# A change to a kernel

A Trainium2 kernel in raw Bass. Each change is traced through the code before it is run; then its result is given, and at the end why.

## The inputs

From the reference program:

~~~python
D_MODEL = 2048
BATCH = 1
SEQ = 128
DEPTH = 2
DEC_BATCH = 1
DEC_SEQ = 128
PAST_LEN = 128
GRID_W = 64
HEAD_DIM = 128
N_Q_HEADS = D_MODEL // HEAD_DIM
N_KV_HEADS = 4
Q_PER_KV = N_Q_HEADS // N_KV_HEADS
ATTN_WIDTH = N_Q_HEADS * HEAD_DIM
KV_WIDTH = N_KV_HEADS * HEAD_DIM
WINDOW = 128
BLOCK = 128
ROPE_BASE = 10000.0
SSD_WIDTH = 2 * D_MODEL
SSD_HEADDIM = 64
N_SSD_HEADS = SSD_WIDTH // SSD_HEADDIM
D_STATE = 128
N_SSD_GROUPS = 8
HEADS_PER_GROUP = N_SSD_HEADS // N_SSD_GROUPS
SSD_CHUNK = 128
D_CONV = 5
BC_WIDTH = N_SSD_GROUPS * D_STATE
CONV_WIDTH = SSD_WIDTH + 2 * BC_WIDTH
EPS = 1e-6
IN_SPLITS = (ATTN_WIDTH, KV_WIDTH, KV_WIDTH, ATTN_WIDTH, CONV_WIDTH, SSD_WIDTH, N_SSD_HEADS, N_SSD_HEADS, D_MODEL, D_MODEL)
IN_WIDTH = 19584
kernel_name = 'bidir_ssd_swa_hybrid_dit_step'
~~~

The reference program's inputs, by name, type and shape:

~~~text
x_prompt: float32 [1, 128, 2048]
x_sample: float32 [1, 128, 2048]
c: float32 [1, 2048]
cache_k: float32 [1, 2, 128, 4, 128]
cache_v: float32 [1, 2, 128, 4, 128]
state_ssm_fwd: float32 [1, 2, 64, 64, 128]
state_ssm_bwd: float32 [1, 2, 64, 64, 128]
c_ctx: float32 [2048]
norm_g: float32 [2, 2048]
w_mod: float32 [2, 2048, 6144]
b_mod: float32 [2, 6144]
w_in: float32 [2, 2048, 19584]
conv_w: float32 [2, 5, 6144]
conv_b: float32 [2, 6144]
attn_sink: float32 [2, 16]
a_log_fwd: float32 [2, 64]
a_log_bwd: float32 [2, 64]
dt_bias_fwd: float32 [2, 64]
dt_bias_bwd: float32 [2, 64]
d_skip: float32 [2, 64]
ssd_norm_g: float32 [2, 4096]
w_pa: float32 [2, 2048, 2048]
w_ps: float32 [2, 4096, 2048]
w_out: float32 [2, 2048, 2048]
final_norm_g: float32 [2048]
~~~

## The kernel

This version passes the check below. Parts that the changes do not touch are left out, as marked.

~~~python
from contextlib import ExitStack
import concourse.bass as bass
from concourse import mybir
F32 = mybir.dt.float32
F32R = mybir.dt.float32r
ACT = mybir.ActivationFunctionType
ALU = mybir.AluOpType
AX_X = mybir.AxisListType.X
P = 128
D_MODEL = 2048
DEPTH = 2
TOK = 128
# ... lines 13 to 20 left out
HG = NH // NG
# ... lines 22 to 25 left out
SCALE = HEAD_DIM ** -0.5
N = 512
KT = D_MODEL // P
# ... lines 29 to 55 left out
SLOTS = 5
RING = 4
MOD_N = 1024
# ... lines 59 to 64 left out
    L, lc = divmod(c, CHUNKS)
# ... lines 66 to 71 left out
    after = {}
# ... lines 73 to 83 left out
def on_dve(m):
    q, kt = divmod(m, KT)
    return q == 11 or (kt % 3 != 2 and kt < 15 if q < 7 else kt % 2 == 0)
# ... lines 87 to 95 left out
    for at, n in counts:
# ... lines 97 to 140 left out
class Chain:
    def __init__(self, eng, sem):
        self.eng, self.sem, self.n = eng, sem, 0
    def link(self, ins):
        ins.then_inc(self.sem, 1)
        self.n += 1
        return self.n
    def wait(self, n=None):
# ... lines 149 to 154 left out
def layout(inputs):
# ... lines 156 to 166 left out
    shift, scale, gate = [w_mod[:, :, i * D_MODEL:(i + 1) * D_MODEL].reshape(DEPTH, D_MODEL, -1, n) for i, n in enumerate((N, N, MOD_N))]
    columns = np.concatenate([np.concatenate([shift, scale], axis=3), gate], axis=2)
    given["w_mod"] = columns.reshape(DEPTH, KT, P, 6, MOD_N).transpose(0, 3, 1, 2, 4)
    both = np.stack([given["state_ssm_fwd"][0], given["state_ssm_bwd"][0]], axis=1)
# ... lines 171 to 173 left out
def build(nc, a, o):
    with ExitStack() as ctx:
# ... lines 176 to 181 left out
        hT_h = sb("hT_h", [P, KT, 256], F32R)
        hT_l = sb("hT_l", [P, KT, 256], F32R)
# ... lines 184 to 200 left out
        def part(n, at=None):
# ... lines 202 to 219 left out
        h32 = [part(1024, 1024 * i) for i in range(4)]
# ... lines 221 to 223 left out
        xT = part(4096, 5376)
# ... lines 225 to 254 left out
        mcol = sb("mcol", [P, 2, 2, KT])
        SA = sb("SA", [P, NQ, NH])
# ... lines 257 to 262 left out
        PM = ctx.enter_context(nc.psum_tensor("PM", [P, 4, 512], F32))
# ... lines 264 to 275 left out
        S = {}
        def s_(name):
            if name not in S:
                S[name] = sem(name)
            return S[name]
# ... lines 281 to 301 left out
        def hi_half(act, c, i, n=N):
# ... lines 303 to 306 left out
            act.activation(w_h[:, k % RING, :, 0:n], half_raw(k, n), ACT.Copy).then_inc(hi_ready, 1)
        def lo_half(dve, c, i, n=N):
            k = K(c, i)
            dve.wait_ge(hi_ready, k + 1)
            dve.tensor_tensor(w_l[:, k % RING, :, 0:n], half_raw(k, n),
                              w_h[:, k % RING, :, 0:n].bitcast(F32), ALU.subtract).then_inc(lo_ready, 1)
        def mm_half(pe, c, i, kind, banks, hi, lo, last=7):
# ... lines 314 to 321 left out
            for kk in range(2):
                kt, wh = 2 * i + kk, w_h[:, k % RING, kk, :]
                if kind == "tok":
                    for s in range(2):
                        tk = slice(s * TOK, (s + 1) * TOK)
                        pe.matmul(tok_out(s), hi[:, kt, tk], wh, start=kt == 0, stop=False, skip_group_check=True)
                        pe.matmul(tok_out(s), lo[:, kt, tk], wh, start=False, stop=False, skip_group_check=True)
                else:
                    for t in range(tiles):
                        cs = slice(t * P, (t + 1) * P)
                        pe.matmul(ch_out(t), wh[:, cs], hi[:, kt], start=kt == 0 and t % 2 == 0, stop=False, skip_group_check=True)
                        pe.matmul(ch_out(t), wh[:, cs], lo[:, kt], start=False, stop=False, skip_group_check=True)
            pe.wait_ge(lo_ready, k + 1)
            for kk in range(2):
                kt, wl = 2 * i + kk, w_l[:, k % RING, kk, :]
                if kind == "tok":
                    for s in range(2):
                        mm = pe.matmul(tok_out(s), hi[:, kt, s * TOK:(s + 1) * TOK], wl, start=False, stop=kt == last_kt,
                                       skip_group_check=True)
                else:
                    for t in range(tiles):
                        mm = pe.matmul(ch_out(t), wl[:, t * P:(t + 1) * P], hi[:, kt], start=False, stop=kt == last_kt,
                                       skip_group_check=True)
            mm.then_inc(w_used, 1)
        def mod_tile(pe, m):
            q, kt = divmod(m, KT)
            first = kt == min(k % KT for k in PE_TILES if k // KT == q)
# ... lines 349 to 360 left out
            for j in range(4):
                mm = pe.matmul(A[32 * j:32 * j + 32, 3, 0:256], cond[:, kt, :], held[:, j * 256:(j + 1) * 256],
                               start=first, stop=kt == KT - 1, skip_group_check=True)
# ... lines 364 to 371 left out
        def tile_add(dve, m):
            q, kt = divmod(m, KT)
# ... lines 374 to 380 left out
            for s in range(2):
                acc, c = mod_sums(q, s), cond[:, kt, s:s + 1]
                if first:
                    ins = dve.tensor_scalar(acc, raw[:, n % SLOTS, :], c, None, ALU.mult)
                else:
                    ins = dve.scalar_tensor_tensor(out=acc, in0=raw[:, n % SLOTS, :], scalar=c, in1=acc, op0=ALU.mult, op1=ALU.add)
            ins.then_inc(mod_added, 1)
# ... lines 388 to 396 left out
        def mod_evac(act, q):
            if q < 4 or q == 10:
                act.wait_ge(mod_used, max(i for i, m in enumerate(PE_TILES) if m // KT == q) + 1)
            else:
                act.wait_ge(s_("mod_summed"), q - 3 - (q == 11))
            act.wait_ge(s_("modsb_read"), q)
            act.activation(modsb[:], A[:, 3, 0:256], ACT.Copy).then_inc(s_("mod_evac"), 1)
        def cols_out(q):
            return A[:, 0, 0:16] if q == 0 else A[:, 3, 256:272] if q < 4 else A[:, 2, 0:16]
        def mod_cols(pe, q):
            pe.wait_ge(s_("mod_evac"), q + 1)
            pe.wait_ge(s_("modsb_read"), q)
            for c in range(2):
                mm = pe.matmul(cols_out(q)[:, c * 8:(c + 1) * 8], modsb[:, c * P:(c + 1) * P], cst[:, K_MOD:K_MOD + 8],
                               start=c == 0, stop=True, skip_group_check=True)
            mm.then_inc(s_("mod_cols"), 1)
        def mod_scale(dve, ch, q, cols_done):
            layer, g = MOD_CHUNKS[q]
            dve.wait_ge(s_("mod_cols"), cols_done)
            ks = slice(4 * g, 4 * g + 4)
            for w in range(2):
                ins = dve.tensor_tensor(mcol[:, :, w, ks].rearrange("p s (j c) -> p c j s", c=2),
                                        cols_out(q).rearrange("p (c w j s) -> p w c j s", c=2, w=2, s=2)[:, w],
                                        modcol[:, layer, w, ks].rearrange("p (j c) -> p c j", c=2)
                                        .unsqueeze(3).to_broadcast([P, 2, 2, 2]), ALU.add)
            ins.then_inc(s_("modsb_read"), 1)
            dve.wait_ge(s_("modsb_read"), q + 1)
            ch.link(dve.scalar_tensor_tensor(out=mcol[:, :, 1, ks], in0=mcol[:, :, 1, ks], scalar=1.0,
# ... lines 425 to 430 stand in the diff
            dve.tensor_tensor(modg[:, half], modsb[:], gbias[:, half], ALU.add).then_inc(s_("modsb_read"), 1)
        def bank_wait(pe, par, use):
            pe.wait_ge(bank_free[par], use + 1)
        def chunk_done(eng, c, n=8):
            eng.wait_ge(w_used, K(c, n - 1) + 1)
        def wait_alone(eng, semaphore, value):
            eng.wait_ge(semaphore, value)
            eng.sem_inc(wait_passed, 1)
        def end_phase(eng):
            eng.drain().then_inc(phase_done[me[0]], 1)
        def after_phase(eng, L, idx):
            for e, semaphore in phase_done.items():
                if e != me[0]:
                    wait_alone(eng, semaphore, L * PHASES + idx + 1)
        def span(start, n):
            return slice(start, start + n) if isinstance(start, int) else bass.ds(start, n)
        def taps(j, tile):
            return chw[:, j * 48 + tile:j * 48 + tile + 1]
        def pair(par):
            return PM[:, 2 * par:2 * par + 2, :]
        def bc_banks(k):
            return (pair(1), pair(0), A[:, 1:3, :], pair(1))[k]
        def psum_sub(banks, t):
# ... lines 454 to 459 stand in the diff
            def load(src):
                n = at[0]
                at[0] += 1
                slot_free(sp, n)
                sp.dma_start(raw[:, n % SLOTS, 0:src.shape[-1]], src).then_inc(raw_loaded[n % SLOTS], DMA)
            def mod_words(m):
                L, col = MOD_CHUNKS[m // KT]
                return a["w_mod"][L, col, m % KT]
            def tile_to_z(m):
                if KT <= m < GROUP_TILES:
                    sp.wait_ge(mod_used, m - Z_SLOTS + 1)
                if FILLERS <= m < FILLERS + 8:
                    chunk_done(sp, PH_PA + 7)
                if m >= FILLERS + 8:
                    sp.wait_ge(mod_used, PE_TILES.index(m - 8) + 1)
                sp.dma_start(Zt[:, z_slot(m), :], mod_words(m)).then_inc(z_loaded[z_slot(m)], DMA)
            def half(L, c, i, w, block):
                load(w[L, block, i])
                k = K(c, i)
                if k in RAW_TILES:
                    load(mod_words(RAW_TILES[k]))
                for m in Z_LOAD.get(k, ()):
                    tile_to_z(m)
            def chunk(L, c, w, block, halves=8):
# ... lines 484 to 513 left out
            for t in range(2):
                cs = slice(768 * t, 768 * (t + 1))
# ... lines 516 to 523 left out
        def _(pe):
# ... lines 525 to 538 left out
                return pe.matmul(out, lhsT, rhs, start=start, stop=stop, skip_group_check=True)
            pe.wait_ge(s_("const_loaded"), DMA)
            pe.wait_ge(s_("c_loaded"), 2 * DMA)
            transpose(A[:, 0, 0:32], rows[0:32, 2]).then_inc(s_("c_T"), 1)
            pe.wait_ge(s_("mod_rows_loaded"), 4 * DMA)
            transpose(A[:, 1, 0:96], rows[0:96, 3]).then_inc(s_("mod_rows_T"), 1)
            end_phase(pe)
            pe.wait_ge(s_("cond_ready"), 1)
            def layer(L, more):
                base, ub = L * CHUNKS, L * USES
                def rows_T():
                    pe.wait_ge(s_("rows_loaded"), (L + 1) * 4 * DMA)
                    if L == 0:
                        pe.wait_ge(s_("modsb_read"), 4)
                    else:
                        pe.wait_ge(s_("mod_evac"), 11)
                    transpose(A[:, 3, 0:120], rows[0:120, 0])
                    transpose(A[:, 3, 120:240], rows[0:120, 1])
                    transpose(A[:, 3, 240:320], rows[0:80, 2]).then_inc(s_("rows_T"), 1)
                def x_T(q):
                    pe.wait_ge(s_("xn_ready"), L * 4 + q + 1)
                    if L == 0 and q == 2:
                        pe.wait_ge(s_("modcol_ready"), 1)
                    if L == 0 and q == 3:
                        pe.wait_ge(s_("xT_copied"), 2)
# ... lines 564 to 570 stand in the diff
                            mm = transpose(x_banks(q)[:, t // 2, (t % 2) * 256 + s * P:(t % 2) * 256 + (s + 1) * P],
                                           src[:, s, (4 * q + t) * P:(4 * q + t + 1) * P])
                    mm.then_inc(s_("xn_T"), 1)
                def dt_T():
                    pe.wait_ge(s_("dt_copied"), L + 1)
                    for s in range(2):
                        mm = transpose(A[:, 0, 256 + s * P:256 + (s + 1) * P], dtT[:, s * P:(s + 1) * P])
                    mm.then_inc(s_("dt_T"), 1)
                if L == 0:
                    for m in range(KT):
                        mod_tile(pe, m)
                        if m in (12, 13, 14):
                            x_T(m - 12)
                    mod_cols(pe, 0)
                    x_T(3)
                    for m in range(KT, KT + AHEAD):
                        mod_tile(pe, m)
                else:
                    gate = FILLERS
                    for m in range(8):
                        mod_tile(pe, gate + m)
                    for q in range(3):
                        x_T(q)
                        if q == 0:
                            for m in range(8, 10):
                                mod_tile(pe, gate + m)
# ... lines 597 to 609 stand in the diff
                        bank_wait(pe, 0, ub + U_BC)
                    mm_half(pe, c, i, "ch" if lc else "dt", bc_banks(lc - 1) if lc else A[:, 0:1, :], hT_h, hT_l)
                    if L == 0:
                        for m in Z_RUN.get(at, ()):
                            mod_tile(pe, m)
                        if at in (4, 12, 20):
                            mod_cols(pe, (4, 12, 20).index(at) + 1)
                    else:
                        if at == 1:
                            x_T(3)
                        if at < 3:
                            for m in range(10 + 2 * at, 12 + 2 * at):
                                mod_tile(pe, gate + m)
                    if at == 23:
                        rows_T()
                    if at == 27:
                        dt_T()
                end_phase(pe)
                end_phase(pe)
                def log_decays():
                    pe.wait_ge(s_("dA_ready"), L + 1)
                    pe.wait_ge(s_("chw_ready"), L + 1)
                    pe.wait_ge(s_("const_cast"), 1)
                    fp32(A[:, 3, 0:256].rearrange("p (d s n) -> p d s n", d=2, s=2)[:, 0], Umat, SA[:, 8:10, :], True)
                    fp32(A[:, 3, 0:256].rearrange("p (d s n) -> p d s n", d=2, s=2)[:, 1], Lmat, SA[:, 10:12, :], False)
# ... lines 635 to 640 left out
                halves(base + PH_BC + 3, "ch", 1, ub + U_BC + 1, hT_h, hT_l, {3: [log_decays]})
# ... lines 642 to 721 left out
                def ssd_body(g, steps):
                    halves(base + PH_SSD + g * 2, "ch", 0, ub + U_SSD + g, hT_h, hT_l, steps)
                    halves(base + PH_SSD + g * 2 + 1, "tok", 1, ub + U_SSD + g, hT_h, hT_l, steps, first=8)
# ... lines 725 to 730 left out
                def ps_body(j, steps):
                    halves(base + PH_PS + j * 3, "tok", 0, ub + U_PS + j, hT_h, hT_l, steps)
# ... lines 733 to 741 left out
                def k_T():
# ... lines 743 to 746 left out
                    for b, src in enumerate((kraw, qt[:, 1], qt[:, 0])):
                        for h in range(N_KV):
                            mm = transpose(A[:, b, h * P:(h + 1) * P], src[:, h * P:(h + 1) * P])
                    mm.then_inc(s_("k_T"), 1)
                halves(base + PH_KV, "tok", 0, ub + U_KV, hT_h, hT_l, {5: [lambda: mod_cols(pe, 6)]} if L == 0 else {})
                halves(base + PH_KV + 1, "tok", 1, ub + U_KV, hT_h, hT_l, {7: [k_T]})
# ... lines 753 to 787 left out
                def q_body(g, steps):
                    st = dict(steps)
                    st[13] = [lambda: q_scores(g)]
                    halves(base + PH_Q + g * 2, "tok", 0, ub + U_Q + g, hT_h, hT_l, st)
                    halves(base + PH_Q + g * 2 + 1, "ch", 1, ub + U_Q + g, hT_h, hT_l, st, first=8)
# ... lines 793 to 807 left out
                def pa_body(j, steps):
                    c = base + PH_PA + j * 2
                    halves(c, "tok", 0, ub + U_PA + j, hT_h, hT_l, steps)
# ... lines 811 to 842 left out
        def _(act):
            me[0] = "act"
            ch = Chain(act, act_chain)
            F = ACT
# ... lines 847 to 855 left out
            act.activation(cond[:, :, 0:2].rearrange("p k s -> p s k"), A[:, 0, 0:32].rearrange("p (s k) -> p s k", s=2), F.Silu)\
                .then_inc(s_("cond_ready"), 1)
            act.wait_ge(s_("mod_rows_T"), 1)
            act.activation(modcol[:].rearrange("p l w k -> p (l w k)"), A[:, 1, 0:96], F.Copy).then_inc(s_("modcol_ready"), 1)
            end_phase(act)
            def squares_x(j, x_chunks):
                act.wait_ge(s_("x_loaded"), 2 * DMA)
                if x_chunks:
                    act.wait_ge(s_("xnew"), x_chunks)
                for s in range(2):
                    if ch.n:
                        ch.wait()
                    ch.link(act.activation(sq_dump, x2[:, s, j * N:(j + 1) * N], F.Square, accum_out=ssx[:, s, j:j + 1]))
                if x_chunks > 4 and j < 3:
                    ch.wait()
                    act.sem_inc(s_("squared"), 1)
                if j == 3:
                    ch.wait()
                    act.sem_inc(s_("ss_ready"), 1)
                    ch.reset()
            def layer(L, more):
                base = L * CHUNKS
                def params():
                    act.wait_ge(s_("rows_T"), L + 1)
                    act.activation(chw[:], A[:, 3, 0:320], F.Copy).then_inc(s_("chw_ready"), 1)
# ... lines 881 to 889 stand in the diff
                        .then_inc(s_("xT_copied"), 1)
                def dt_copy():
                    chunk_done(act, base + PH_DT)
                    act.activation(dtT, A[:, 0, 0:256], F.Copy).then_inc(s_("dt_copied"), 1)
                def dt_exp():
                    act.wait_ge(s_("dt_abs"), L + 1)
                    act.activation(dte, dtd, F.Exp, scale=-1.0).then_inc(s_("dt_exp"), 1)
                def dt_ln():
                    act.wait_ge(s_("dt_u"), L + 1)
                    act.activation(dtv, dtu, F.Ln).then_inc(s_("dt_ln"), 1)
                def center(k):
                    chunk_done(act, base + PH_BC + k)
                    act.wait_ge(s_("chw_ready"), L + 1)
                    act.wait_ge(s_("conv_silu"), L * 12 + k)
                    if L and k == 0:
                        act.wait_ge(s_("x_stored"), L * 8 * DMA)
                    for t in range(4):
                        mm = act.activation(xc[:, t * 256:(t + 1) * 256].rearrange("p (s n) -> p s n", s=2),
                                            psum_sub(bc_banks(k), t), F.Identity,
                                            bias=taps(5, 32 + 4 * k + t), scale=taps(2, 32 + 4 * k + t))
                    mm.then_inc(s_("conv_center"), 1)
                def bc_silu(k):
                    act.wait_ge(s_("conv_done"), L * 12 + k + 1 + ONE)
                    act.activation(BC[:, 4 * k:4 * k + 4, :].rearrange("p t n -> p (t n)"), xc, F.Silu)\
                        .then_inc(s_("conv_silu"), 1)
                def H_hi():
                    act.wait_ge(s_("acsT_done"), L + 1)
                    act.activation(H[:].rearrange("p d s n -> p (d s n)"), A[:, 0, :], F.Copy).then_inc(s_("H_hi"), 1)
# ... lines 918 to 924 left out
                if L == 0:
# ... lines 926 to 933 left out
                    act.activation(sel[:], sel32, F.Copy).then_inc(s_("const_cast"), 1)
# ... lines 935 to 951 left out
                def cb_odd(q):
                    act.wait_ge(s_("cb_done"), L * NG + q + 1)
                    act.activation(BC[:, q, :], A[:, q % 4, 0:256], F.Copy)
                    act.activation(Bt(q), A[:, q % 4, 256:384], F.Copy).then_inc(s_("cb_odd"), 1)
# ... lines 956 to 960 left out
                def xt_evac(q):
# ... lines 962 to 964 left out
                    act.activation(xt[:], PM[:, 2:4, :], F.Copy).then_inc(s_("xt_ready"), 1)
                def exp(q, h):
# ... lines 967 to 971 left out
                    for d in range(2):
                        for s in range(2):
                            ins = act.activation(e[:, d, s, :], A[:, 2 + h % 2, (2 * d + s) * P:(2 * d + s + 1) * P],
                                                 F.Relu, scale=-1.0, bias=SA[:, 2 * d + s, q * HG + h:q * HG + h + 1])
                    ch.link(ins)
                    ch.wait()
                    act.activation(e, e, F.Exp, scale=-1.0).then_inc(s_("exp_done"), 1)
                def y_hi(q):
                    act.wait_ge(s_("yT_done"), L * NG + q + 1)
                    src = A[:, 0:2, :] if q == NG - 1 else PM[:, 2:4, :]
                    for t in range(4):
                        mm = act.activation(yT_h[:, q * 4 + t, :], src[:, t // 2, (t % 2) * 256:(t % 2 + 1) * 256], F.Copy,
                                            scale=chw[:, 288 + q * 4 + t:289 + q * 4 + t])
                    mm.then_inc(s_("y_hi"), 1)
                def stores(q):
                    act.wait_ge(s_("stf_done"), L * NG + q + 1)
                    act.activation(xw[:], A[:, 2:4, :], F.Copy).then_inc(s_("st_stored"), 1)
                def squares(q):
# ... lines 990 to 995 left out
                    act.activation(sm[:, 0, 0:2], ss[:], F.Copy).then_inc(s_("yss_ready"), 1)
# ... lines 997 to 1003 left out
                def conv(g):
# ... lines 1005 to 1009 left out
                    for t in range(4):
                        mm = act.activation(xc[:, t * 256:(t + 1) * 256].rearrange("p (s n) -> p s n", s=2),
                                            psum_sub(pair(0), t), F.Identity,
                                            bias=taps(5, 4 * g + t), scale=taps(2, 4 * g + t))
                    mm.then_inc(s_("conv_center"), 1)
                def silu(g):
                    act.wait_ge(s_("conv_done"), L * 12 + 4 + g + 1)
                    ins = act.activation(xc, xc, F.Silu)
                    ins.then_inc(s_("xc_ready"), 1)
                    act.wait_ge(s_("xc_ready"), L * NG + g + 1)
                    act.sem_inc(s_("conv_silu"), 1)
# ... lines 1021 to 1034 left out
                def sigmoid(c, use):
# ... lines 1036 to 1040 left out
                    act.sem_inc(bank_free[0], 1)
# ... lines 1042 to 1062 left out
                def k_evac():
                    after_phase(act, L, 5)
                    chunk_done(act, base + PH_KV)
                    act.activation(qt[:, 0], PM[:, 0], F.Copy).then_inc(s_("kc_ready"), 1)
                def kT_evac():
                    act.wait_ge(s_("k_T"), L + 1)
                    act.activation(kT[:].rearrange("p g b n -> p b g n"),
                                   A[:, 0:3, :].rearrange("p b (g n) -> p b g n", g=4), F.Copy).then_inc(s_("kT_ready"), 1)
                    chunk_done(act, base + PH_KV + 1)
                    act.wait_ge(s_("kv_loaded"), (L + 1) * 2 * DMA)
                    act.activation(vA[:, 2], PM[:, 2], F.Copy)
                    act.activation(vA[:, 1], PM[:, 3], F.Copy).then_inc(bank_free[1], 1)
# ... lines 1075 to 1079 left out
                def q_evac(g):
                    chunk_done(act, base + PH_Q + g * 2)
                    act.wait_ge(s_("q_T"), L * 4 + g + ONE)
                    act.activation(qt[:, 0], PM[:, 0], F.Copy).then_inc(s_("qc_ready"), 1)
                def qT_evac(g):
                    act.wait_ge(s_("q_T"), L * 4 + g + 1 + ONE)
                    act.wait_ge(s_("scores_done"), L * 4 + g + ONE)
                    act.activation(qT[:].rearrange("p s h n -> p s (h n)"), A[:, 0:2, :], F.Copy).then_inc(s_("qT_ready"), 1)
                def soft(g):
                    act.wait_ge(s_("nm_ready"), L * 4 + g + 1)
                    act.wait_ge(s_("p_T"), L * 4 + g + ONE)
                    for h in range(4):
                        act.activation(Pc[:, h], A[:, 2, h * P:(h + 1) * P], F.Exp, bias=sm[:, 1, h:h + 1], scale=SCALE,
                                       accum_out=sm[:, 2, h:h + 1])
                    for h in range(4):
                        act.activation(Pl[:, h], A[:, h // 2, (h % 2) * 256:(h % 2 + 1) * 256], F.Exp,
                                       bias=sm[:, 1, 4 + h:5 + h], scale=SCALE, accum_out=sm[:, 2, 4 + h:5 + h])
                    act.activation(sm[:, 4], sm[:, 3], F.Exp).then_inc(s_("exps_done"), 1)
                def attn_steps(q):
                    G = L * 4 + q
                    def pT_evac():
                        act.wait_ge(s_("p_T"), G + 1 + ONE)
                        act.activation(PT[:], A[:, 0:3, :], F.Copy).then_inc(s_("PT_ready"), 1)
# ... lines 1103 to 1105 left out
                    def a_hi():
                        act.wait_ge(s_("a_read"), G + 1 + ONE)
                        act.activation(aT_h[:, span(q * 4, 4), :],
                                       zaT.rearrange("p (k n) -> p k n", k=4), F.Copy).then_inc(s_("a_hi"), 1)
# ... lines 1110 to 1119 left out
                def m_hi(q):
                    act.wait_ge(s_("m_T"), L * 4 + q + 1 + ONE)
                    act.activation(mT_h[:, span(q * 4, 4), :],
                                   m_banks(q).rearrange("p b (k n) -> p (b k) n", k=2), F.Copy).then_inc(s_("m_hi"), 1)
# ... lines 1124 to 1157 left out
            for t in range(2):
                act.activation(x2[:, 1, 768 * t:768 * (t + 1)], x2[:, 1, 768 * t:768 * (t + 1)], F.Copy, scale=rstd[:, 1:2])\
                    .then_inc(s_("y_act"), 1)
        @block.vector
        def _(dve):
# ... lines 1163 to 1172 left out
            def tt(out, a_, b_, op):
                return dve.tensor_tensor(out, a_, b_, op)
            dve.sem_inc(bank_free[0], 1)
            dve.sem_inc(bank_free[1], 1)
# ... lines 1177 to 1183 left out
            def rope(src, out):
                x = src.rearrange("p (h c f w) -> p h c f w", h=4, c=2, f=2)
# ... lines 1186 to 1189 left out
                tt(ov, src.rearrange("p (h n) -> p h n", h=4),
                   cst[:, K_COS:K_COS + P].unsqueeze(1).to_broadcast([P, 4, P]), ALU.mult)
                for f in range(2):
                    for c in range(2):
                        k = tt(r[:, :, c, f], x[:, :, c, 1 - f],
                               sin[:, c, f].unsqueeze(1).to_broadcast([P, 4, 32]), ALU.mult)
                ch.link(k)
                ch.wait()
                return tt(out, out, rtmp, ALU.add)
            tap_done = {}
            def conv_taps(banks, tile, freed, which=(0, 1, 3, 4)):
# ... lines 1201 to 1204 left out
                for j in which:
                    d = j - 2
                    lo_, hi_ = max(0, -d), TOK - max(0, d)
                    for t, (acc, u) in enumerate(at):
# ... lines 1209 to 1211 left out
                        ins = dve.scalar_tensor_tensor(out=o_, in0=u[:, :, lo_ + d:hi_ + d], scalar=taps(j, tile + t),
                                                       in1=o_, op0=ALU.mult, op1=ALU.add)
                        if not (j == 4 and t == 3):
                            tap_done[t] = ch.link(ins)
                if which[-1] == 4:
                    ins.then_inc(freed, 1)
            def x_rstd(count):
                dve.wait_ge(s_("ss_ready"), count)
                ch.link(dve.tensor_reduce(rstd[:], ssx[:], AX_X, ALU.add))
                ch.wait()
                dve.tensor_scalar(rstd[:], rstd[:], 1.0 / D_MODEL, EPS, ALU.mult, ALU.add).then_inc(s_("mean_ready"), 1)
                dve.wait_ge(s_("rstd_ready"), count)
            def resid(L, j, par):
                if j == 0 and par == 0:
                    after_phase(dve, L, 8)
                chunk_done(dve, L * CHUNKS + PH_OUT + j * 2 + par)
                dve.wait_ge(s_(f"gb_loaded{par}"), (L * 2 + j + 1) * 4 * DMA)
                tt(gb[par][:], pair(par), gb[par][:], ALU.mult).then_inc(bank_free[par], 1)
                dve.wait_ge(bank_free[par], L * USES + U_OUT + j + 2)
                tt(x2[:, :, span(j * (2 * N) + par * N, N)], gb[par][:], xch[par][:], ALU.add).then_inc(s_("xnew"), 1)
            def layer(L, more):
                base, ub = L * CHUNKS, L * USES
                def norm_x(q):
                    cs = slice(q * N, (q + 1) * N)
                    for s in range(2):
                        ins = dve.tensor_scalar((xn if L else x2)[:, s, cs], x2[:, s, cs], rstd[:, s:s + 1], None, ALU.mult)
                    ins.then_inc(s_("xn_ready"), 1)
# ... lines 1239 to 1262 stand in the diff
                    ch.link(tt(z4, A[:, 0, 256:512].rearrange("p (s n) -> p s n", s=2),
                               dtb.unsqueeze(1).to_broadcast([P, 2, 2 * NH]), ALU.add))
                    ch.wait()
                    dve.scalar_tensor_tensor(out=dtd, in0=dtz, scalar=-1.0, in1=dtz, op0=ALU.mult, op1=ALU.max).then_inc(s_("dt_abs"), 1)
                def dt_u():
                    dve.wait_ge(s_("dt_exp"), L + 1)
                    dve.tensor_scalar(dtu, dte, 1.0, None, ALU.add).then_inc(s_("dt_u"), 1)
                def dt_end():
                    dve.wait_ge(s_("dt_u"), L + 1)
                    ch.link(dve.tensor_scalar(dtd, dtu, -1.0, None, ALU.add))
                    ch.wait()
                    ch.link(tt(dte, dte, dtd, ALU.subtract))
                    dve.wait_ge(s_("dt_ln"), L + 1)
                    ch.link(dve.reciprocal(dtu, dtu))
                    ch.wait()
                    ch.link(tt(dte, dte, dtu, ALU.mult))
                    ch.link(dve.scalar_tensor_tensor(out=dtz, in0=dtz, scalar=0.0, in1=dtv, op0=ALU.max, op1=ALU.add))
                    ch.wait()
                    dt_v = SA[:, 4:8, :].rearrange("p (d s) n -> p s d n", d=2)
                    ch.link(tt(dt_v, dte.rearrange("p (s d n) -> p s d n", s=2, d=2),
                               dtz.rearrange("p (s d n) -> p s d n", s=2, d=2), ALU.add))
                    ch.wait()
                    for d in range(2):
                        ins = tt(SA[:, 8 + 2 * d:10 + 2 * d, :], SA[:, 4 + 2 * d:6 + 2 * d, :],
                                 arow[:, d * NH:(d + 1) * NH].unsqueeze(1).to_broadcast([P, 2, NH]), ALU.mult)
                    ins.then_inc(s_("dA_ready"), 1)
                    end_phase(dve)
                    end_phase(dve)
                def conv_bc(k, half):
                    par, use = ((1, 0), (0, 0), (0, 1), (1, 1))[k]
                    if half == 0:
                        dve.wait_ge(s_("conv_center"), L * 12 + k + 1)
                    conv_taps(bc_banks(k), 32 + 4 * k, bank_free[par], ((0, 1), (3, 4))[half])
                    if half:
                        dve.wait_ge(bank_free[par], ub + U_BC + use + 2)
                        dve.sem_inc(s_("conv_done"), 1)
                def cumulative():
                    dve.wait_ge(s_("acs_ready"), L + 1)
                    ch.link(dve.tensor_copy(SA[:, 0:4, :].rearrange("p q n -> p (q n)"), A[:, 3, 0:256]))
                    ch.wait()
                    tt(SA[:, 12:14, :], A[:, 3, 256:384].rearrange("p (d n) -> p d n", d=2), SA[:, 0:4:2, :], ALU.subtract)\
                        .then_inc(s_("tail_ready"), 1)
                def H_lo():
                    dve.wait_ge(s_("H_hi"), L + 1)
                    Hl = H[64:128].rearrange("p d s n -> p (d s n)")
                    tt(Hl, A[64:128, 0, :], Hl.bitcast(F32), ALU.subtract).then_inc(s_("H_ready"), 1)
                def decay_dt():
                    dve.wait_ge(s_("ew_exp"), L + 1)
                    ch.link(tt(SA[:, 12:14, :], SA[:, 12:14, :], SA[:, 4:8:2, :], ALU.mult))
                st = {27: [params], 31: [dt_abs, lambda: conv_bc(0, 0)], 32: [dt_u, lambda: conv_bc(0, 1)], 33: [dt_end],
                      34: [lambda: conv_bc(1, 0)], 35: [lambda: conv_bc(1, 1)], 37: [lambda: conv_bc(2, 0)],
                      38: [lambda: conv_bc(2, 1)], 39: [H_lo, cumulative]}
                if L == 0:
                    x_rstd(1)
                    for q in range(4):
# ... lines 1318 to 1325 stand in the diff
                else:
                    def residual_done():
                        resid(L - 1, 1, 1)
                        end_phase(dve)
                    def first_h():
# ... lines 1331 to 1339 stand in the diff
                        h(3)
                    st[2] = [residual_done]
                    st[3] = [first_h]
                    for q in range(1, 4):
                        st[3 + q] = [lambda q=q: h_lo(q)]
                for at in range(8 * FIRST):
                    g, (lc, ii) = at // 8, divmod(at % 8, 2)
                    lo_half(dve, base + lc, 2 * g + ii, N if lc else 2 * NH)
                    for step in st.get(at, ()):
                        step()
                    if at == 8:
                        ch.reset()
                halves(base + PH_BC + 3, st, first=32)
                ch.reset()
                def cb_even(q):
                    dve.wait_ge(s_("cb_done"), L * NG + q + 1)
                    dve.tensor_copy(BC[:, q, :], A[:, q % 4, 0:256])
                    dve.tensor_copy(Bt(q), A[:, q % 4, 256:384]).then_inc(s_("cb_even"), 1)
                def masked(q):
                    if q == 0:
                        dve.wait_ge(s_("cb_even"), L * 4 + 4)
                        dve.wait_ge(s_("cb_odd"), L * 4 + 4)
                    for d, mask in enumerate((Umat, Lmat)):
                        ins = tt(CBm(q)[:, d], CB(q), mask.unsqueeze(1).to_broadcast([P, 2, P]), ALU.mult)
                    ch.link(ins)
                def M(q, h):
# ... lines 1366 to 1370 left out
                    ch.link(tt(ev, ev, SA[:, 4:8, q * HG + h].unsqueeze(2).to_broadcast([P, 4, P]), ALU.mult))
                    ch.wait()
                    ch.link(tt(e, e, CBm(q), ALU.mult))
                    ch.wait()
                    tt(e[:, 0], e[:, 0], e[:, 1], ALU.add).then_inc(s_("M_ready"), 1)
                def y_off(q):
                    dve.wait_ge(s_("yoff_done"), L * NG + q + 1)
                    hv = "p (h n) -> p h n"
                    for d, to in enumerate((yo, yo_b)):
                        ins = tt(to.rearrange(hv, h=HG), A[:, d, :].rearrange(hv, h=HG),
                                 SA[:, 14 + d, q * HG:(q + 1) * HG].unsqueeze(2).to_broadcast([P, HG, HP]), ALU.mult)
                    ins.then_inc(s_("yoff_read"), 1)
                    dve.wait_ge(s_("yoff_read"), L * NG + q + 1)
                    ch.link(tt(yo, yo, yo_b, ALU.add))
                def add_y(q):
# ... lines 1386 to 1388 left out
                    tt(y[:], y[:], A[:, 0:2, :], ALU.add).then_inc(s_("y_read"), 1)
                    dve.wait_ge(s_("y_read"), G + 1)
                    ch.link(tt(y[:, 1], y[:, 1], yo, ALU.add))
                    ch.wait()
                    dve.wait_ge(bank_free[1], ub + U_SSD + q + 2)
                    tt(y[:], y[:], zs[:], ALU.mult).then_inc(s_("yz_ready"), 1)
                def scale_y(q):
                    dve.wait_ge(s_("yrstd_ready"), L * NG + q + 1)
                    for s in range(2):
                        ins = dve.tensor_scalar(y[:, s], y[:, s], rstd[:, s:s + 1], None, ALU.mult)
                    ins.then_inc(s_("yn_ready"), 1)
                def y_lo(q):
                    dve.wait_ge(s_("y_hi"), L * NG + q + 1)
                    src = A[:, 0:2, :] if q == NG - 1 else PM[:, 2:4, :]
                    for t in range(4):
                        ins = dve.scalar_tensor_tensor(out=yT_l[:, q * 4 + t, :], in0=src[:, t // 2, (t % 2) * 256:(t % 2 + 1) * 256],
                                                       scalar=chw[:, 288 + q * 4 + t:289 + q * 4 + t],
                                                       in1=yT_h[:, q * 4 + t, :].bitcast(F32), op0=ALU.mult, op1=ALU.subtract)
                    ins.then_inc(s_("yT_read"), 1)
# ... lines 1408 to 1419 left out
                def conv_2(g):
                    conv_taps(pair(0), 4 * g, bank_free[0], (3, 4))
                    dve.wait_ge(bank_free[0], ub + U_SSD + g + 2)
                    dve.sem_inc(s_("conv_done"), 1)
# ... lines 1424 to 1435 left out
                def gate_s(q):
# ... lines 1437 to 1440 left out
                    ins = tt(x2[:, :, cs], PM[:, 2:4, :], sg[:], ALU.mult)
                    ins.then_inc(s_("sg_used"), 1)
                    dve.wait_ge(s_("sg_used"), L * 8 + q + 1 + ONE)
                    dve.sem_inc(bank_free[1], 1)
# ... lines 1445 to 1466 left out
                def k_rope():
# ... lines 1468 to 1472 left out
                    dve.sem_inc(bank_free[0], 1)
# ... lines 1474 to 1479 left out
                def q_rope(g):
# ... lines 1481 to 1487 left out
                    dve.sem_inc(bank_free[0], 1)
                def maxima(g):
# ... lines 1490 to 1497 left out
                    ch.link(dve.scalar_tensor_tensor(out=v(1), in0=v(0), scalar=SCALE, in1=sk, op0=ALU.mult, op1=ALU.max))
                    ch.wait()
                    ch.link(dve.tensor_scalar(sm[:, 1], sm[:, 1], -1.0, None, ALU.mult))
                    ch.wait()
                    tt(v(3), v(1), sk, ALU.add).then_inc(s_("nm_ready"), 1)
                def normalize(g):
                    G = L * 4 + g
                    dve.wait_ge(s_("exps_done"), G + 1)
                    ch.link(tt(sm[:, 5], sm[:, 2], sm[:, 4], ALU.add))
# ... lines 1507 to 1509 left out
                    tt(Pc[:], Pc[:], sm[:, 5, 0:4].unsqueeze(2).to_broadcast([P, 4, P]), ALU.mult)
                    tt(Pl[:], Pl[:], sm[:, 5, 4:8].unsqueeze(2).to_broadcast([P, 4, 256]), ALU.mult).then_inc(s_("p_ready"), 1)
                def attn_steps(q):
                    G = L * 4 + q
                    def a_mul():
# ... lines 1515 to 1517 left out
                        for s in range(2):
                            ins = tt(zv[:, :, s], A[:, 3 - s, :].rearrange("p (h n) -> p h n", h=4), zv[:, :, s], ALU.mult)
                        ins.then_inc(s_("a_read"), 1)
                        dve.wait_ge(s_("a_hi"), G + 1)
                        sl = span(q * 4, 4)
                        tt(aT_l[:, sl, :], zaT.rearrange("p (k n) -> p k n", k=4), aT_h[:, sl, :].bitcast(F32), ALU.subtract)\
# ... lines 1524 to 1535 left out
                def gain(j):
                    dve.wait_ge(s_("fng_loaded"), DMA)
                    dve.wait_ge(s_("squared"), j + 1)
                    cs = slice(j * N, (j + 1) * N)
                    tt(x2[:, :, cs], x2[:, :, cs], fng[:, cs].unsqueeze(1).to_broadcast([P, 2, N]), ALU.mult).then_inc(s_("xg_ready"), 1)
                def merge(q):
# ... lines 1542 to 1545 left out
                    tt(m32[:], PM[:, 2:4, :], sg[:], ALU.mult).then_inc(s_("sg_used"), 1)
                    dve.wait_ge(s_("sg_used"), L * 8 + q + 4 + 1 + ONE)
                    dve.sem_inc(bank_free[1], 1)
                    cs = span(q * N, N)
                    tt(m32[:], m32[:], x2[:, :, cs], ALU.add).then_inc(s_("m_ready"), 1)
                def m_lo(q):
                    dve.wait_ge(s_("m_hi"), L * 4 + q + 1)
                    sl = span(q * 4, 4)
                    tt(mT_l[:, sl, :], m_banks(q).rearrange("p b (k n) -> p (b k) n", k=2), mT_h[:, sl, :].bitcast(F32),
                       ALU.subtract).then_inc(s_("mT_ready"), 1)
# ... lines 1556 to 1587 left out
            for t in range(2):
                cs = slice(768 * t, 768 * (t + 1))
                dve.tensor_scalar(x2[:, 0, cs], x2[:, 0, cs], rstd[:, 0:1], None, ALU.mult).then_inc(s_("y_dve"), 1)
            cs = slice(3 * N, 4 * N)
            for s in range(2):
                ins = dve.scalar_tensor_tensor(out=x2[:, s, cs], in0=x2[:, s, cs], scalar=rstd[:, s:s + 1], in1=fng[:, cs],
                                               op0=ALU.mult, op1=ALU.mult)
            ins.then_inc(s_("y_dve"), 1)
        @block.gpsimd
        def _(pool):
# ... lines 1598 to 1609 left out
            def rms(count, width, ready, done):
                wait_alone(pool, s_(ready), count)
                ch.link(pool.tensor_scalar(rstd[:], sm[:, 0, 0:2], 1.0 / width, EPS, ALU.mult, ALU.add))
# ... lines 1613 to 1618 left out
            def layer(L, more):
# ... lines 1620 to 1642 left out
                def ssd_group(q):
# ... lines 1644 to 1648 left out
                    for d in range(2):
                        ins = pool.tensor_tensor(xw[:, d].rearrange(hv, h=HG), xt[:, 0].rearrange(hv, h=HG),
                                                 SA[:, 12 + d, q * HG:(q + 1) * HG].unsqueeze(2).to_broadcast([P, HG, HP]), ALU.mult)
                    ins.then_inc(s_("xw_ready"), 1)
                    if q:
                        wait_alone(pool, s_("yT_done"), G)
                    for s in range(2):
                        ins = pool.tensor_tensor(y[:, s].rearrange(hv, h=HG), xt[:, s].rearrange(hv, h=HG),
                                                 SA[:, 16, q * HG:(q + 1) * HG].unsqueeze(2).to_broadcast([P, HG, HP]), ALU.mult)
                    ins.then_inc(s_("yD_ready"), 1)
# ... lines 1659 to 1704 left out
                def gate_and_x(j):
                    par, cs = j % 2, slice(j * N, (j + 1) * N)
# ... lines 1707 to 1755 left out
~~~

## The check

Each version is built for the chip and then run in the instruction-level simulator with its race detector on. The run must end, and the outputs must be finite and agree with the reference within bounds. A version can fail by a data race, a semaphore race, a deadlock, NaN or inf, wrong values, a read of memory that it has not written, or a refusal by the build. The simulator fills memory that was never written with NaN and refuses most reads of bytes that still belong to an earlier tile.

## Change 1, to the kernel above

~~~diff
--- before.py
+++ after.py
@@ -425,6 +425,7 @@
                                              in1=modcol[:, layer, 2, ks].unsqueeze(1).to_broadcast([P, 2, 4]),
                                              op0=ALU.add, op1=ALU.mult))
             ch.wait()
+            dve.sem_inc(s_("mcol_ready"), 1)
         def mod_gate(dve, q, half, layer):
             dve.wait_ge(s_("mod_evac"), q + 1)
             dve.wait_ge(s_("gbias_loaded"), (layer + 1) * 8 * DMA)
@@ -454,6 +455,9 @@
             return banks[:, t // 2, (t % 2) * 256:(t % 2 + 1) * 256].rearrange("p (s n) -> p s n", s=2)
         def x_banks(q):
             return (pair(1), pair(0), A[:, 1:3, :], pair(0))[q]
+        def h_source(L, q, t, s):
+            at = t * 256 + s * P
+            return x_banks(q)[:, t // 2, at % 512:at % 512 + P] if L else xT[:, q * 1024 + at:q * 1024 + at + P]
         @block.sync
         def _(sp):
             at = [0]
@@ -564,7 +568,8 @@
                     if L and q == 2:
                         pe.wait_ge(s_("modsb_read"), 10)
                     if L and q == 3:
-                        pe.wait_ge(s_("h32_ready"), L * 4 + 2)
+                        pe.wait_ge(s_("h32_ready"), L * 8 + 4)
+                        pe.wait_ge(s_("hT_hi"), L * 8 + 4)
                     src = xn if L else x2
                     for t in range(4):
                         for s in range(2):
@@ -597,13 +602,14 @@
                 for at in range(8 * FIRST):
                     g, (lc, ii) = at // 8, divmod(at % 8, 2)
                     c, i = base + lc, 2 * g + ii
-                    if at % 8 == 0:
-                        pe.wait_ge(s_("hT_ready"), L * 4 + g + 1)
+                    if at % 8 < 2:
+                        pe.wait_ge(s_("hT_ready"), L * 8 + 2 * g + at % 8 + 1)
                     if at in (2, 4, 6):
                         if L == 0:
                             pe.wait_ge(s_("xT_copied"), 4)
                         elif at > 2:
-                            pe.wait_ge(s_("h32_ready"), L * 4 + 4)
+                            pe.wait_ge(s_("h32_ready"), L * 8 + 8)
+                            pe.wait_ge(s_("hT_hi"), L * 8 + 8)
                     if at == 2:
                         bank_wait(pe, 1, ub + U_BC)
                     if at == 4:
@@ -881,9 +887,18 @@
                     act.wait_ge(s_("small_loaded"), (L + 1) * 5 * DMA)
                     act.activation(arow, arow, F.Exp).then_inc(s_("arow_exp"), 1)
                 def h_hi(q):
-                    act.wait_ge(s_("h32_ready"), L * 4 + q + 1)
-                    act.activation(hT_h[:, 4 * q:4 * q + 4].rearrange("p k n -> p (k n)"), h32[q], F.Copy)\
-                        .then_inc(s_("hT_hi"), 1)
+                    act.wait_ge(s_("mcol_ready"), L * 4 + q + 1)
+                    if L == 0:
+                        act.wait_ge(s_("xT_copied"), q + 1)
+                    else:
+                        act.wait_ge(s_("xn_T"), L * 4 + q + 1)
+                    for t in range(4):
+                        for s in range(2):
+                            kt = 4 * q + t
+                            ins = act.activation(hT_h[:, kt, s * P:(s + 1) * P], h_source(L, q, t, s), F.Identity,
+                                                 bias=mcol[:, s, 0, kt:kt + 1], scale=mcol[:, s, 1, kt:kt + 1])
+                        if t % 2:
+                            ins.then_inc(s_("hT_hi"), 1)
                 def xT_copy(q):
                     act.wait_ge(s_("xn_T"), q + 1)
                     act.activation(xT[:, q * 1024:(q + 1) * 1024], x_banks(q).rearrange("p b n -> p (b n)"), F.Copy)\
@@ -1239,24 +1254,25 @@
                 def params():
                     dve.wait_ge(s_("arow_exp"), L + 1)
                     dve.tensor_scalar(arow, arow, -1.0, None, ALU.mult).then_inc(s_("arow_ready"), 1)
-                def h(q):
+                def h(q, pairs=(0, 1)):
                     if L == 0:
                         dve.wait_ge(s_("xT_copied"), q + 1)
                     else:
                         dve.wait_ge(s_("xn_T"), L * 4 + q + 1)
-                    for t in range(4):
-                        for s in range(2):
-                            at = t * 256 + s * P
-                            kt = 4 * q + t
-                            src = x_banks(q)[:, t // 2, at % 512:at % 512 + P] if L else xT[:, q * 1024 + at:q * 1024 + at + P]
-                            ins = dve.tensor_scalar(h32[q][:, at:at + P], src, mcol[:, s, 1, kt:kt + 1], mcol[:, s, 0, kt:kt + 1],
-                                                    ALU.mult, ALU.add)
-                    ins.then_inc(s_("h32_ready"), 1)
-                def h_lo(q):
-                    dve.wait_ge(s_("hT_hi"), L * 4 + q + 1)
-                    hs = hT_h[:, 4 * q:4 * q + 4].rearrange("p k n -> p (k n)")
-                    tt(hT_l[:, 4 * q:4 * q + 4].rearrange("p k n -> p (k n)"), h32[q], hs.bitcast(F32), ALU.subtract)\
-                        .then_inc(s_("hT_ready"), 1)
+                    for pr in pairs:
+                        for t in (2 * pr, 2 * pr + 1):
+                            for s in range(2):
+                                at, kt = t * 256 + s * P, 4 * q + t
+                                ins = dve.tensor_scalar(h32[q][:, at:at + P], h_source(L, q, t, s), mcol[:, s, 1, kt:kt + 1],
+                                                        mcol[:, s, 0, kt:kt + 1], ALU.mult, ALU.add)
+                        ins.then_inc(s_("h32_ready"), 1)
+                def h_lo(q, pairs=(0, 1)):
+                    for pr in pairs:
+                        dve.wait_ge(s_("hT_hi"), L * 8 + 2 * q + pr + 1)
+                        dve.wait_ge(s_("h32_ready"), L * 8 + 2 * q + pr + 1)
+                        ks = slice(4 * q + 2 * pr, 4 * q + 2 * pr + 2)
+                        tt(hT_l[:, ks].rearrange("p k n -> p (k n)"), h32[q][:, 512 * pr:512 * pr + 512],
+                           hT_h[:, ks].rearrange("p k n -> p (k n)").bitcast(F32), ALU.subtract).then_inc(s_("hT_ready"), 1)
                 def dt_abs():
                     dve.wait_ge(s_("dt_T"), L + 1)
                     z4 = dtz.rearrange("p (s n) -> p s n", s=2)
@@ -1318,8 +1334,9 @@
                         norm_x(q)
                     dve.wait_ge(s_("modcol_ready"), 1)
                     mod_scale(dve, ch, 0, 1)
-                    h(0)
-                    h_lo(0)
+                    for pr in range(2):
+                        h(0, (pr,))
+                        h_lo(0, (pr,))
                     for g in range(3):
                         st[8 * g + 6] = [lambda g=g: mod_scale(dve, ch, g + 1, g + 2), lambda g=g: h(g + 1)]
                         st[8 * g + 7] = [lambda g=g: h_lo(g + 1)]
@@ -1331,9 +1348,10 @@
                         x_rstd(L + 1)
                         norm_x(0)
                         norm_x(1)
-                        h(0)
+                        for pr in range(2):
+                            h(0, (pr,))
+                            h_lo(0, (pr,))
                         norm_x(2)
-                        h_lo(0)
                         norm_x(3)
                         h(1)
                         h(2)
~~~

### Trace

1. The hunks, in order.
 - `mod_scale` gains `dve.sem_inc(s_("mcol_ready"), 1)` after `ch.wait()`.
 - `h_source` is new: PSUM `x_banks(q)` if `L`, else SBUF `xT`.
 - `x_T(3)` in layer 1 waits `h32_ready` and `hT_hi` at `L * 8 + 4`.
 - The PE first loop waits `hT_ready` at `at % 8` 0 and 1, and `h32_ready`/`hT_hi` at `L * 8 + 8`.
 - `h_hi` on ACT computes `hT_h` from `h_source` and `mcol` with eight Identity activations; it formerly copied `h32[q]`.
 - `h` and `h_lo` on DVE work in pairs of k-tiles, each incrementing per pair.
 - The L=0 start and `first_h` interleave `h` and `h_lo` by pairs.

2. `mcol_ready`. Who writes `mcol` before ACT reads it? DVE writes it in `mod_scale`; `ch.wait()` covers the last link, and the earlier `modsb_read` wait covers the two additions. The increment follows both. Layer 0 prints calls for q = 0 to 3, giving 1 to 4, and `h_hi(q)` needs q + 1. Layer 1 needs 5 to 8; those calls stand in lines left out. The older `h` needed the same values, so the demand is not new. Can layer 1's `mod_scale` overwrite `mcol` under layer 0's ACT reads? DVE has passed `hT_hi` up to 8 in `h_lo(3)` before later work, which closes it.

3. Counts. Pair pr of q increments `h32_ready`, `hT_hi` and `hT_ready` once each, so 8 per layer. `h_hi` increments at t = 1 and t = 3. For q = 0, pr = 0, `h_lo` waits 1 and 1; for q = 2, pr = 1 it waits 6; for q = 3, pr = 1 it waits 8. Layer 1 runs 9 to 16. On PE, `at = 0` uses i = 0, kt 0 and 1, wait 1; `at = 1` uses kt 2 and 3, wait 2; `at = 8` waits 3; `at = 25` (g = 3) waits 8 and reads kt 14 and 15. The k-tiles match the counts.

4. DVE reading its own `h32`. Formerly `hT_hi` implied that `h32` was complete, because ACT read it. Now ACT does not read it, so is the subtraction exposed to unfinished writes? `dve.wait_ge(s_("h32_ready"), L * 8 + 2 * q + pr + 1)` stands in front of it. The last of four `tensor_scalar` carries the increment, and VectorE is strict FIFO. That is closed.

5. ACT reading `xT` in layer 0. ACT writes `xT` in `xT_copy`, and `h_hi` waits `xT_copied` at q + 1, its own engine's completion. DVE also reads `xT`, but it is SBUF; two readers there are harmless. The bias and scale are `[P, 1]` SBUF operands, and Identity with such operands is legal on ACT, `center` included.

6. Overwrites of the PSUM source in layer 1. `x_T(3)` writes `pair(0)` over q = 1: values 12 and 12 require both readers' four pairs. PE at `at = 2` writes `pair(1)`: it passed `hT_ready` 10 at `at = 1`, and `h_lo(0)` pair 1 waited both `hT_hi` 10 and `h32_ready` 10. At `at = 4` and 6, both counts must be 16, so `pair(0)` and `A[:, 1:3]` are free. These are ordered.

7. `hT_h` from the previous layer. Layer 0's PE matmuls read `hT_h` until late. Does ACT now write it too early, having dropped its `h32_ready` wait? Its `xn_T` wait for L = 1 is on a PE transpose issued after those matmuls, and the Trainium skill states that matmuls complete in program order. DVE's layer 0 reads precede `xn_ready`, which PE waits for. So the write is ordered.

8. A cycle? In `first_h`, DVE runs `h(0, (0,))`, then `h_lo(0, (0,))`, waiting for ACT's 9. ACT needs `mcol_ready` 5 and `xn_T` 5; the latter needs `norm_x(0)`, already issued, and neither needs DVE's later work. For `h(3)`, PE issues `x_T(3)` at `at = 1` after waiting `hT_ready` 10, given by `h_lo(0)` before `norm_x(2)`, and then 12 on the other two, from h(1) and `h_hi(1)`. The call order of `h_hi` on ACT is in lines left out; its waits are no stronger than before. No cycle appears.

9. Two engines on one PSUM bank in layer 1. `h(0, (0,))` on DVE waits `xn_T` at 5 and reads `x_banks(0)` = `pair(1)`, that is PM banks 2 and 3; for t = 0 and 1 the bank is 2. `h_hi(0)` on ACT waits `mcol_ready` 5 and `xn_T` 5, then reads the same: `x_banks(q)[:, t // 2, ...]`, t = 0, 1 in bank 2, all 128 partitions. Does any line order the two readers? `h` waits for nothing from ACT; `h_hi` waits for nothing that `h` increments. Formerly ACT read `h32[q]` in SBUF after `h32_ready`, so DVE alone touched these banks. The removed `h32_ready` wait was that order.

10. Is a shared read harmless? The Trainium skill's PSUM page says that ScalarE and VectorE reading one bank and quadrant together raise `PSUM_COLLISION`, reads against reads included, and that colliding readers mostly get wrong data. The same `xn_T` increment releases both engines, so an overlap on bank 2 is expected. It repeats for q = 1 (banks 0 and 1), q = 2 (`A[:, 1:3]`) and q = 3.

11. Does surrounding code keep such pairs apart? `y_lo` waits `y_hi`, `m_lo` waits `m_hi`, `H_lo` waits `H_hi`, and `conv_bc` at half 0 waits `conv_center`. `cb_even` and `cb_odd` run on two engines; if they take the q their names say, they use banks of opposite parity through `q % 4`. The new pair stands alone in having neither order nor separate banks.

12. Weighing. Counts, buffer reuse and operands hold, with no hang or unwritten read found. The one fault is the unordered ACT and DVE access to the same x banks in layer 1. It should be reported as a PSUM bank conflict before any output comparison. The remaining doubt is whether the detector treats two reads of a bank as a conflict. The forecast is a data race of the bank kind.

Verdict before the run: it fails with a data race (chance of passing: 30 in 100).

### Result

The version failed with a data race.

~~~text
PsumBankConflict: PSUM bank conflict (core 0): Activation READ(PM) and the earlier DVE READ(PM) both use PSUM bank 2, partitions 0-31, and nothing orders them: the earlier instruction is DVE instruction #1265 and engine Activation is only synchronized with DVE instructions through #1259.
Prior Instruction I-27589 : DVE TensorScalarPtr out=[dt.float32@arena_set+384:[[9472, 128], [1, 128]]] in=[dt.float32@PM_set+1408:[[2048, 128], [1, 128]], dt.float32@mcol_set+49:[[64, 128], [1, 1]], dt.float32@mcol_set+33:[[64, 128], [1, 1]]] op0=AluOpType.mult reverse0=False op1=AluOpType.add reverse1=False apply_transpose=False is_tensor_scalar_addr=False is_scalar_tensor_tensor=False is_tensor_tensor_scan=False negate_second_output=False  update:S[h32_ready]++1
Current Instruction I-22666 : ACT Activation wait:S[xn_T]>=5 out=[dt.float32r@hT_h_set:[[4096, 128], [1, 128]]] in=[dt.float32@PM_set+1024:[[2048, 128], [1, 128]], dt.float32@mcol_set:[[64, 128], [1, 1]], dt.float32@mcol_set+16:[[64, 128], [1, 1]], 0] func=ActivationFunctionType.Identity 
~~~

## Why change 1 failed

Another version passed the same check. Against the failing version (the hunks that bear on the fault; one other is left out):

~~~diff
--- before.py
+++ after.py
@@ -887,18 +887,25 @@
                     act.wait_ge(s_("small_loaded"), (L + 1) * 5 * DMA)
                     act.activation(arow, arow, F.Exp).then_inc(s_("arow_exp"), 1)
                 def h_hi(q):
+                    if L and q:
+                        act.wait_ge(s_("h32_ready"), L * 8 + 2 * q + 2)
+                        act.activation(hT_h[:, 4 * q:4 * q + 4].rearrange("p k n -> p (k n)"), h32[q], F.Copy)\
+                            .then_inc(s_("hT_hi"), 2)
+                        return
                     act.wait_ge(s_("mcol_ready"), L * 4 + q + 1)
-                    if L == 0:
+                    if L:
+                        act.wait_ge(s_("xn_T"), L * 4 + q + 1)
+                    else:
                         act.wait_ge(s_("xT_copied"), q + 1)
-                    else:
-                        act.wait_ge(s_("xn_T"), L * 4 + q + 1)
-                    for t in range(4):
-                        for s in range(2):
-                            kt = 4 * q + t
-                            ins = act.activation(hT_h[:, kt, s * P:(s + 1) * P], h_source(L, q, t, s), F.Identity,
-                                                 bias=mcol[:, s, 0, kt:kt + 1], scale=mcol[:, s, 1, kt:kt + 1])
-                        if t % 2:
-                            ins.then_inc(s_("hT_hi"), 1)
+                    for pr in range(2):
+                        if L and pr:
+                            act.wait_ge(s_("h32_ready"), L * 8 + 1)
+                        for t in (2 * pr, 2 * pr + 1):
+                            for s in range(2):
+                                kt = 4 * q + t
+                                ins = act.activation(hT_h[:, kt, s * P:(s + 1) * P], h_source(L, q, t, s), F.Identity,
+                                                     bias=mcol[:, s, 0, kt:kt + 1], scale=mcol[:, s, 1, kt:kt + 1])
+                        ins.then_inc(s_("hT_hi"), 1)
                 def xT_copy(q):
                     act.wait_ge(s_("xn_T"), q + 1)
                     act.activation(xT[:, q * 1024:(q + 1) * 1024], x_banks(q).rearrange("p b n -> p (b n)"), F.Copy)\
@@ -1260,6 +1267,8 @@
                     else:
                         dve.wait_ge(s_("xn_T"), L * 4 + q + 1)
                     for pr in pairs:
+                        if L and q == 0 and pr == 0:
+                            dve.wait_ge(s_("hT_hi"), L * 8 + 1)
                         for t in (2 * pr, 2 * pr + 1):
                             for s in range(2):
                                 at, kt = t * 256 + s * P, 4 * q + t
@@ -1348,9 +1357,8 @@
                         x_rstd(L + 1)
                         norm_x(0)
                         norm_x(1)
-                        for pr in range(2):
-                            h(0, (pr,))
-                            h_lo(0, (pr,))
+                        h(0, (1, 0))
+                        h_lo(0)
                         norm_x(2)
                         norm_x(3)
                         h(1)
~~~

In layer 1 `h_hi(0)` waits for `mcol_ready` and `xn_T` and then reads `x_banks(0)` = `pair(1)`. DVE's `h(0, (0,))` reads the same place after `xn_T` alone, and neither engine waits for the other's reads of that bank; the `mcol_ready` wait orders ACT only after DVE's earlier `mod_scale`. The message names the pair: DVE reads `PM_set+1408`, which is 1024 + 384, t = 1, s = 1, and carries the `h32_ready` increment. ACT reads `PM_set+1024`, t = 0, s = 0, under `xn_T>=5`. Both lie in bank 2. In the passing kernel `h_hi` waited for `h32_ready` and copied `h32[q]` from SBUF, so of these two engines only DVE read these banks here.

The repair cures it. For q above 0 in layer 1, ACT again copies `h32[q]`. For q = 0, `h(0, (1, 0))` puts DVE on bank 3 while ACT reads bank 2. DVE then waits `hT_hi` 9 before bank 2, and ACT waits `h32_ready` 9 before bank 3.

The deciding rule stands in the message and on the Trainium skill's PSUM page: two engines on one bank and quadrant must be ordered, two reads included. That page measured `PSUM_COLLISION` and mostly wrong data for colliding reads, so on a chip the results would be at risk if the reads overlap, as is likely here (not run).

The trace in hindsight. Step 9 decided it: it found that `h` and `h_hi` share bank 2 for t = 0 and 1, and that the removed `h32_ready` wait had been their order; step 10 supplied the read-against-read rule. The recounted values 10, 12 and 16 for layer 1 hold. The result settles step 12's doubt: the detector does report READ against READ. Step 2's layer 1 `mod_scale` calls, step 8's order of `h_hi` calls, and step 11's claim that the pair "stands alone" rest on lines left out.

To carry over. When a change moves a ScalarE read from an SBUF copy to the PSUM source that VectorE also reads, check that the two engines' reads of each bank are ordered, because dropping the wait on the copy drops that order even though neither engine writes the bank.
